# A change to a kernel

A Trainium2 kernel in raw Bass. Each change is traced through the code before it is run; then its result is given, and at the end why.

## The inputs

From the reference program:

~~~python
D_MODEL = 2048
BATCH = 1
SEQ = 256
DEPTH = 2
N_EVEN = (DEPTH + 1) // 2
N_ODD = DEPTH // 2
NORM_EPS = 1e-6
SSM_INNER = D_MODEL
SSM_HEADDIM = 64
SSM_HEADS = SSM_INNER // SSM_HEADDIM
SSM_GROUPS = 4
SSM_HEADS_PER_GROUP = SSM_HEADS // SSM_GROUPS
SSM_STATE = 128
SSM_CONV_WIDTH = 4
SSM_CHUNK = 128
SSM_CONV_DIM = SSM_INNER + 2 * SSM_GROUPS * SSM_STATE
CONF_WIDTH = D_MODEL // 2
CONF_CONV_WIDTH = 31
AB_IN = SSM_INNER + SSM_CONV_DIM + SSM_HEADS + 2 * CONF_WIDTH
AB_OUT = SSM_INNER + CONF_WIDTH
SC_WIDTH = D_MODEL // 2
SC_CONV_WIDTH = 3
NSA_HEAD_DIM = 128
NSA_HEADS = D_MODEL // NSA_HEAD_DIM
NSA_KV_HEADS = 4
NSA_GROUP = NSA_HEADS // NSA_KV_HEADS
CMP_BLOCK = 32
CMP_STRIDE = 16
SLC_BLOCK = 64
N_SELECT = 16
N_LOCAL = 2
WINDOW = 512
NSA_QBLOCK = 32
ROPE_THETA = 10000.0
NSA_Q = NSA_HEADS * NSA_HEAD_DIM
NSA_KV = NSA_KV_HEADS * NSA_HEAD_DIM
CD_IN = 3 * SC_WIDTH + NSA_Q + 6 * NSA_KV + 3 * NSA_HEADS
CD_OUT = SC_WIDTH + NSA_Q
FFN_CONV_WIDTH = 3
~~~

The reference program's inputs, by name, type and shape:

~~~text
x: float32 [1, 256, 2048]
positions: int32 [1, 256]
mix_norm: float32 [2, 2048]
ffn_norm: float32 [2, 2048]
final_norm: float32 [2048]
ab_w_in: float32 [1, 2048, 7200]
ssm_conv_w: float32 [1, 4, 3072]
ssm_conv_b: float32 [1, 3072]
ssm_dt_bias: float32 [1, 32]
ssm_a_log: float32 [1, 32]
ssm_d: float32 [1, 32]
ssm_norm: float32 [1, 2048]
conf_dw_w: float32 [1, 31, 1024]
conf_dw_b: float32 [1, 1024]
conf_ln_g: float32 [1, 1024]
conf_ln_b: float32 [1, 1024]
ab_w_out: float32 [1, 3072, 2048]
cd_w_in: float32 [1, 2048, 8240]
sc_conv_w: float32 [1, 3, 1024]
nsa_cmp_pe: float32 [1, 2, 32, 128]
nsa_cmp_w1: float32 [1, 2, 4096, 128]
nsa_cmp_w2: float32 [1, 2, 128, 128]
cd_w_out: float32 [1, 3072, 2048]
ffn_w_up: float32 [2, 2048, 11264]
ffn_conv_w: float32 [2, 3, 11264]
ffn_conv_b: float32 [2, 11264]
ffn_w_down: float32 [2, 5632, 2048]
~~~

## The kernel

This version passes the check below. Parts that the changes do not touch are left out, as marked.

~~~python
from contextlib import ExitStack
import numpy as np
import concourse.bass as bass
from concourse import mybir
F32 = mybir.dt.float32
F32R = mybir.dt.float32r
I32 = mybir.dt.int32
ACT = mybir.ActivationFunctionType
ALU = mybir.AluOpType
AXX = mybir.AxisListType.X
ds = bass.ds
P = 128
D = 2048
SEQ = 256
NT = SEQ // P
# ... lines 16 to 18 left out
CW = 512
RING = 4
# ... lines 21 to 29 left out
NSA_HEADS, KVH, HD = 16, 4, 128
SC = 1024
QC, KVC, GATEC = 3 * SC, 3 * SC + D, 3 * SC + D + 6 * KVH * HD
NGATE = 3 * NSA_HEADS
CB, CSTRIDE = 32, 16
NCMP = (SEQ - CB) // CSTRIDE + 1
SCALE = float(HD) ** -0.5
NEG = -1e30
# ... lines 38 to 42 left out
        self.unit, self.tile, self.groups, self.units, self.kt = unit, tile, groups, units, kt
        self.unit_end, self.tile_end = unit + groups * units, tile + 4 * groups
# ... lines 45 to 47 left out
    spans, unit, tile = {}, 0, 0
# ... lines 49 to 51 left out
        unit, tile = spans[name].unit_end, spans[name].tile_end
    for layer in range(2):
# ... lines 54 to 59 left out
SPANS = plan()
def kt_at(unit):
    return next((s.kt for s in SPANS.values() if s.unit <= unit < s.unit_end), 4)
def ahead(e, step, n, offsets=(2, 3, 4, 5)):
    kts = [kt_at(e + k) for k in offsets]
# ... lines 65 to 85 left out
V_GROUPS = (3, 5)
# ... lines 87 to 99 left out
    count, last, waiting = 0, [0, 0], None
    for q in range(1, CONF_LAST + 1):
        for slot in range(5 if q == CONF_LAST else 4):
# ... lines 103 to 120 left out
CONF_PRODUCTS, CONF_MULTIPLIES, CONF_ADDS, CONF_ADDED, CONF_OPS = conf_rows()
HALF_ROWS = sum(len(CONF_ACT[q]) for q in range(1, 4))
# ... lines 123 to 129 stand in the diff
    first = 6.28125
# ... lines 131 to 145 left out
def build(nc, x, positions, inv_freq, mix_norm, ffn_norm, final_norm, ab_w_in, ssm_conv_w, ssm_conv_b,
# ... lines 147 to 150 left out
    with stack:
# ... lines 152 to 154 left out
        def at(name, offset, shape, dtype):
            return nc.alloc_sbuf_tensor_at(name, shape, dtype, offset=base + offset)
# ... lines 157 to 163 left out
        places = {}
# ... lines 165 to 168 left out
        U = take("norm_in", [P, DT, 2 * SEQ], F32R)
        Y = take("mixed", [P, 24, 2 * SEQ], F32R)
# ... lines 171 to 173 left out
        SG = take("gate", [P, 4, SEQ], F32)
        BC = take("bc", [P, 8, SEQ], F32)
        CA = take("ca", [P, 8, SEQ], F32)
        PAR = take("params", [P, PTILES * P], F32)
        IDENT = take("ident", [P, P], F32)
# ... lines 179 to 181 left out
        IDENT_R = at("ident_r", places["tri"], [P, P], F32R)
        MASK_R = at("causal", places["ust"], [P, P], F32R)
# ... lines 184 to 188 left out
        CMPM = take("cmp_mask", [P, NT, NCMP], F32)
        CMP1 = take("cmp_keep", [P, NT, NCMP], F32)
        SMALL = take("small", [P, 672], F32)
        ZX = at("zx", places["mixed"], [P, 24, 2 * SEQ], F32)
# ... lines 193 to 198 left out
        CP = at("conf_pad", places["mixed"] + 32768, [P, 8, CONF_PAD], F32)
        CE = at("c_exp", places["mixed"] + 41984, [P, HPG * P], F32)
        ST = at("state", places["mixed"] + 46080, [P, HPG * HP], F32)
        CBM = at("cb_masked", places["mixed"] + 48128, [P, 2, P], F32)
        WS_RAW = at("ws_raw", places["bc"], [P, DT, NGATE], F32)
        WS_TAIL = at("ws_tail", places["bc"], [P, DT, NGATE], F32R)
        WS_HEAD = at("ws_head", places["bc"] + 4 * DT * NGATE, [P, DT, NGATE], F32R)
        XDT = at("x_dt", places["rstd"], [P, NT, HPG * HP], F32)
        BTOK = at("b_tok", places["sin"], [P, STATE], F32)
# ... lines 208 to 217 stand in the diff
        OST = at("out_stage", places["norm_in"] + 16384, [P, NT, D], F32)
# ... lines 219 to 227 left out
        RVAR, RSQ, RNEW, RTOK = (SMALL[:, 664 + 2 * i:666 + 2 * i] for i in range(4))
# ... lines 229 to 239 left out
        POSI = at("pos_i", places["small"] + 4 * 384, [P, SEQ], I32)
        GT = SMALL[:, 0:96]
        MX, SUMS, FAC = SMALL[:, 96:104], SMALL[:, 104:112], SMALL[:, 112:120]
# ... lines 243 to 249 stand in the diff
        par_first, par_landed, misc_landed = sem("par_first"), sem("par_landed"), sem("misc_landed")
# ... lines 251 to 256 left out
        ws_landed, w1_landed, w2_landed = sem("ws_landed"), sem("w1_landed"), sem("w2_landed")
# ... lines 258 to 260 left out
        cols_done = sem("cols_done")
        half_copied = sem("half_copied")
        bank_read = sem("bank_read")
# ... lines 264 to 279 left out
        y_ready = sem("y_ready")
# ... lines 281 to 291 left out
        pos_landed, conf_heads, xs_scaled, d_skip_ready = (
            sem(n) for n in ("pos_landed", "conf_heads", "xs_scaled", "d_skip_ready"))
        conv_in, gates_in, gates_ready = sem("conv_in"), sem("gates_in"), sem("gates_ready")
        gates_summed, gates_scaled = sem("gates_summed"), sem("gates_scaled")
# ... lines 296 to 306 stand in the diff
        def col(name, i=0):
# ... lines 308 to 334 left out
        def _(sp):
# ... lines 336 to 338 left out
            def load_group(weights, s4, units, kt, column, begin=0):
                for u in range(begin, units):
                    if not (isinstance(s4, int) and s4 == 0 and u < RING):
                        sp.wait_ge(cols_done, s4 * (4 * RING) + 4 * (u - RING + 1))
                    src = weights[u * kt * P:(u + 1) * kt * P, column].rearrange("(k p) n -> p k n", p=P)
                    dst = WRAW[:, u % RING, 0:kt * CW].rearrange("p (k n) -> p k n", k=kt)
                    sp.dma_start(dst, src).then_inc(raw_landed[u % RING], 16)
            def load_unit(weights, s4, slot, u, kt, column):
                sp.wait_ge(cols_done, s4 * (4 * RING) + 4 * (slot - RING + 1))
                src = weights[u * kt * P:(u + 1) * kt * P, column].rearrange("(k p) n -> p k n", p=P)
                dst = WRAW[:, slot, 0:kt * CW].rearrange("p (k n) -> p k n", k=kt)
                sp.dma_start(dst, src).then_inc(raw_landed[slot], 16)
            def load_groups(weights, s, first, n, column):
                step, a = s.units // RING, s.unit // RING + first * (s.units // RING)
                if n > 2:
                    with sp.Fori(0, n) as i:
                        load_group(weights, i * step + a, s.units, s.kt, ds(i * CW + column, CW))
                else:
                    for i in range(n):
                        load_group(weights, i * step + a, s.units, s.kt, ds(i * CW + column, CW))
            def load_mlp(layer):
                up, down = ffn_w_up[layer], ffn_w_down[layer]
                for b, (h0, n) in enumerate(CHUNKS):
                    s = SPANS[f"up{layer}{b}"]
                    with sp.Fori(0, n // 4) as i:
# ... lines 364 to 369 stand in the diff
                    else:
# ... lines 371 to 391 left out
            load_groups(ab_w_out[0], SPANS["out0"], 0, 4, 0)
# ... lines 393 to 408 stand in the diff
            for j in range(2 * NT):
                t, half = j // 2, ds((j % 2) * (D // 2), D // 2)
                sp.wait_ge(store_ready if j % 2 == 0 else out_read, 2 * (t + 1))
# ... lines 412 to 414 left out
        def _(pool):
            steps = [0]
            def link(ins):
                steps[0] += 1
                ins.then_inc(pool_step, 1)
                pool.wait_ge(pool_step, steps[0])
# ... lines 421 to 453 left out
            pool.wait_ge(bank_read, SPANS["out0"].tile + 4)
            pool.tensor_copy(IDENT_R[:, :], IDENT[:, :]).then_inc(mask_ready, 1)
            link(pool.memset(MASK_R[:, :].bitcast(F32), 0.0))
            pool.affine_select(out=MASK_R[:, :], in_=MASK_R[:, :].bitcast(F32), compare_op=ALU.is_ge, fill=NEG,
                               base=0, pattern=[[-1, P]], channel_multiplier=1).then_inc(mask_ready, 1)
            pool.wait_ge(fg_landed, 16)
            for i in range(3):
                part = slice(i * CW, (i + 1) * CW)
                for t in range(NT):
                    pool.wait_ge(bank_read, SPANS["down12"].tile + 4 * i + 2 * (t + 1))
                    pool.tensor_tensor(HG[:, t, part], H[:, t, part], FG[:, part], ALU.mult).then_inc(out_gained, 1)
        @block.scalar
        def _(act):
# ... lines 467 to 470 left out
            def link(ins):
                steps[0] += 1
                ins.then_inc(act_step, 1)
                act.wait_ge(act_step, steps[0])
            def heads(s4, off, kt=4):
                act.wait_ge(raw_landed[off % RING], s4 * 16 + 16 * (off // RING + 1))
                act.activation(WHEAD[:, off % RING, 0:kt * CW], WRAW[:, off % RING, 0:kt * CW], ACT.Copy)\
                   .then_inc(heads_ready, 1)
# ... lines 479 to 588 left out
            def row_group(s, e, i, kts, norm=None, gain=None, late=False):
                if norm is not None and not kts:
                    row_squares(norm, s, i)
                for k, kt in enumerate(kts):
                    heads(e // RING, k + 2, kt)
                    if k == (1 if late else 0) and norm is not None:
                        row_squares(norm, s, i)
                    if k == (2 if late else 1) and gain is not None:
                        if i == 3:
                            root(norm)
                        turned_heads(norm, i, gain)
# ... lines 600 to 772 left out
            def v_rows(q, e):
                j = 16 + 4 * V_GROUPS.index(q)
                for t in range(NT):
                    act.wait_ge(cols_done, e * 4 - 4 + 2 * (t + 1))
                    act.activation(ZX[:, j:j + 4, SEQ + t * P:SEQ + (t + 1) * P],
                                   bank[t][:, :].rearrange("p (g d) -> p g d", g=KVH), ACT.Copy, scale=RTOK[:, t:t + 1])\
# ... lines 779 to 787 stand in the diff
                act.activation(KC0, bank[5][:, 0:KVH * NCMP], ACT.Copy).then_inc(kc_ready, 1)
                act.activation(KSW[0:64, :], bank[5][64:128, 0:KVH * NCMP], ACT.Copy).then_inc(kc_ready, 1)
# ... lines 790 to 797 stand in the diff
                    v_rows(q, e)
# ... lines 799 to 807 stand in the diff
                        act.activation(SG[0:64, c, :], YP[64:128, c, 3:3 + SEQ], ACT.Copy).then_inc(swap_ready, 1)
                        act.activation(SG[64:128, c, :], YP[0:64, c, 3:3 + SEQ], ACT.Copy).then_inc(swap_ready, 1)
                if q in (12, 13):
                    for c in range(4):
                        j = 4 * (q - 12) + c
# ... lines 813 to 821 stand in the diff
# ... lines 822 to 834 left out
# ... lines 835 to 880 stand in the diff
# ... lines 881 to 883 left out
            for t in range(NT):
                act.wait_ge(rstd_ready, 4 + t)
                act.wait_ge(out_gained, 6)
                for i in range(2):
                    part = slice(i * CW, (i + 1) * CW)
                    act.activation(OST[:, t, part], HG[:, t, part], ACT.Copy, scale=RTOK[:, t:t + 1]).then_inc(store_ready, 1)
        @block.vector
        def _(dve):
            steps = [0]
            def link(ins):
                steps[0] += 1
                ins.then_inc(dve_step, 1)
                dve.wait_ge(dve_step, steps[0])
            def tails(n, off, kt=4):
                dve.wait_ge(heads_ready, n + off + 1)
                dve.tensor_tensor(WTAIL[:, off % RING, 0:kt * CW], WRAW[:, off % RING, 0:kt * CW],
                                  WHEAD[:, off % RING, 0:kt * CW].bitcast(F32), ALU.subtract).then_inc(tails_ready, 1)
# ... lines 901 to 1214 left out
            def row_group(s, e, i, kts, norm=None, gain=None, late=False):
                if not late:
                    for t in range(NT):
                        row_add(s, e, i, t)
                for k, kt in enumerate(kts):
                    tails(e, k + 2, kt)
                    if late and k == 1:
                        for t in range(NT):
                            row_add(s, e + 2, i, t)
                    if k == 0 and gain is not None and i == 3:
                        variance(norm)
                    if k == (3 if late else 1) and gain is not None:
                        turned_tails(norm, i, gain)
                        if i == 3:
                            norm_factor(norm)
# ... lines 1230 to 1314 left out
            def blocks(i):
                if i:
                    dve.wait_ge(h1_done, i)
                for g in range(KVH):
                    toks = ZX[:, 8 + 4 * i + g, SEQ:2 * SEQ].rearrange("p (m r) -> p r m", r=CSTRIDE)
                    for a in range(CB // CSTRIDE):
                        l = slice(a * CSTRIDE, (a + 1) * CSTRIDE)
                        c0 = PARAMS["pe"][0] + i * CB + a * CSTRIDE
                        dve.tensor_tensor(BLK[:, l, g * NCMP:(g + 1) * NCMP], toks[:, :, a:a + NCMP],
                                          PAR[:, c0:c0 + CSTRIDE].unsqueeze(2).to_broadcast([P, CSTRIDE, NCMP]),
                                          ALU.add).then_inc(blk_ready, 1)
            def y_c_tails(q):
                dve.wait_ge(yc_head, q - 13)
# ... lines 1328 to 1336 stand in the diff
                    dst = lambda c: CA[:, 4 * (q - 10) + c, :]
                else:
                    dst = data
                if q == 0:
                    factors_copied(2)
# ... lines 1342 to 1349 stand in the diff
                    dve.wait_ge(tables_ready, 2)
# ... lines 1351 to 1372 left out
                if q in (14, 15):
                    for c in range(4):
                        j = 4 * (q - 14) + c
# ... lines 1376 to 1384 stand in the diff
                    dve.tensor_tensor(GTT[0:NGATE, :], bank[4][0:NGATE, 0:SEQ], RSTD[0:NGATE, :], ALU.mult)\
# ... lines 1386 to 1390 left out
                if q == COMPRESS[1] + 1:
# ... lines 1392 to 1396 left out
                    link(dve.tensor_tensor(by_head(KSW), by_head(KSW), at_ends(SIN), ALU.mult))
# ... lines 1398 to 1452 stand in the diff
        @block.tensor
        def _(pe):
            def product_group(unit, tile, s, rhs, ready=None, free=FREE_BELOW, after=None):
# ... lines 1456 to 1475 left out
            def product(name, rhs, ready=None, begin=0, end=None, free=None, after=None):
                s = SPANS[name]
                end = s.groups if end is None else end
                if free is not None:
                    product_group(s.unit + s.units * begin, s.tile + 4 * begin, s, rhs, ready, free, after)
                    begin += 1
# ... lines 1482 to 1488 stand in the diff
                               ready[1] + (u + 1) * s.kt if ready[2] else ready[1])
                for t in range(NT):
                    if u == 0:
                        pe.wait_ge(bank_read, s.tile + 4 * i + free[t])
                    dst = bank[banks[t]][:, :]
# ... lines 1494 to 1509 stand in the diff
                s = SPANS[name]
                for pos, (i, u) in enumerate(TURNS_OF_TWO):
                    row_unit(s, i, u, s.unit + pos, lhs, (2 * i, 2 * i + 1), (-5, -4) if i else (-3, -2), ready)
                    if pos == 6 and norm is not None:
                        turn_rows(norm, s, 0)
# ... lines 1515 to 1528 stand in the diff
# ... lines 1529 to 1536 left out
            def turn_behind(n, s, i):
                def go(u):
                    if u == 0:
                        turn_rows(n, s, i)
                return go
            def norm_behind(n, s):
                def go(u):
                    if u == 0:
                        turn_rows(n, s, 3)
                    if u == 2:
                        pe.wait_ge(rstd_ready, n)
                        pe.wait_ge(u_ready, DT * n + 12)
                        for t in range(NT):
                            mm = pe.matmul(bank[5][:, t * P:(t + 1) * P], RTOK[:, t:t + 1].to_broadcast([P, P]), IDENT[:, :],
                                           start=True, stop=True)
                        mm.then_inc(rstd_spread, 1)
# ... lines 1553 to 1752 left out
            def mlp(layer):
                for b, (h0, n) in enumerate(CHUNKS):
# ... lines 1755 to 1759 left out
                    ready = (hid_ready, layer * FT + h0, True)
# ... lines 1761 to 1765 left out
            product("in1", U, (u_ready, 2 * DT, True), 0, 1, FREE_AFTER_ROWS, norm_behind(2, SPANS["down02"]))
# ... lines 1767 to 1773 stand in the diff
                mm.then_inc(h1_done, 1)
# ... lines 1775 to 1789 left out
            pe.matmul(bank[5][:, 0:KVH * NCMP], W2[:, 0:P], S1K, start=True, stop=True).then_inc(kc_done, 1)
            compress(1)
# ... lines 1792 to 1858 stand in the diff
        "ab_w_out", "cd_w_in", "sc_conv_w", "nsa_cmp_pe", "nsa_cmp_w1", "nsa_cmp_w2", "cd_w_out",
# ... lines 1860 to 1878 left out
~~~

## The check

Each version is built for the chip and then run in the instruction-level simulator with its race detector on. The run must end, and the outputs must be finite and agree with the reference within bounds. A version can fail by a data race, a semaphore race, a deadlock, NaN or inf, wrong values, a read of memory that it has not written, or a refusal by the build. The simulator fills memory that was never written with NaN and refuses most reads of bytes that still belong to an earlier tile. The race detector takes semaphore waits and drains, with what follows from them, as order. Queue order serves between TensorE's matmuls and transposes, except in the row-tile case below; on another engine it does not order a compute instruction's write after an earlier compute instruction's read, whatever the distance. It also counts as data races, when nothing orders them, two engines on one PSUM bank and 32-partition quadrant, reads included; two matmuls from different row tiles of one tiling mode into one bank and quadrant; and two Pool instructions in which different Q7 cores both read or both write the same 16 partitions, the cores being counted from each operand's start partition. A wait on an engine's compute instruction covers its earlier compute instructions. Most reads of SBUF or PSUM bytes last written under another tensor's name are refused, padding included.

## Change 1, to the kernel above

~~~diff
--- before.py
+++ after.py
@@ -123,7 +123,11 @@
 COMPRESS = (3, 5, 7)
 FREE_BELOW, FREE_AFTER_ROWS, FREE_AFTER_V = (-3, -2, -1, 0), (-4, -4, -2, 0), (-2, 0, 0, 0)
 CONSTS = 8
+SLOT_GROUP, SLOTS = 9, NSA_HEADS + 3
+CMP_AT = (768, 800)
+OUT1_ORDER = (3, 4, 5, 6, 7, 0, 1, 2)
 TURNS_OF_TWO = ((0, 0), (0, 1), (1, 0), (1, 1), (0, 2), (0, 3), (1, 2), (1, 3))
+W1_PIECES = 4
 ROUNDER = float(1.5 * 2 ** 23)
 PI = 3.1415925
 def _turn_parts():
@@ -208,10 +212,11 @@
         LATS = (at("la_tri", places["gate"], [P, HPG * P], F32), at("la_tri2", places["half"], [P, HPG * P], F32))
         DEC = (ZX[:, 8:12, 0:SEQ], ZX[:, 12:16, 0:SEQ])
         XD2 = ZX[:, 12:14, 0:SEQ]
-        VTOK = at("v_tok", places["norm_in"], [P, NT, 8, HD], F32)
-        PROB = at("prob", places["norm_in"] + 8192, [P, 3, 528], F32)
-        PT = at("prob_t", places["norm_in"] + 16384, [P, 2, 512], F32)
-        PTC = at("prob_tc", places["norm_in"] + 20480, [P, 2, P], F32)
+        PROB = at("prob", places["mixed"], [P, 2, 816], F32)
+        PT = at("prob_t", places["mixed"] + 6528, [P, 6 * P], F32)
+        PTC = at("prob_tc", places["mixed"] + 9600, [P, P], F32)
+        VG = at("v_kept", places["mixed"] + 10112, [P, 2, SEQ], F32)
+        VCT = at("v_cmp", places["mixed"] + 12160, [P, KVH * HD], F32)
         W1 = at("w1", places["mixed"], [P, CB, HD], F32)
         BLK = at("blk", places["ca"], [P, CB, KVH * NCMP], F32)
         HG = at("h_gained", places["norm_in"], [P, NT, D], F32)
@@ -243,7 +248,14 @@
         KCR = SMALL[:, 128:188]
         S1K, KSW, KC0 = SMALL[:, 192:252], SMALL[:, 256:316], SMALL[:, 320:380]
         W2 = SQ[:, :]
-        VCT = SG[0:NCMP, 2:4, :].rearrange("p a b -> p (a b)")
+        def keys_of(t, r):
+            first = 2 * r * P + 256 if t else r * P
+            return slice(first, first + P * (t + 1))
+        def v_tokens(r, g, kb):
+            part = slice(kb * P, (kb + 1) * P)
+            if r == 0 and g >= 2:
+                return VG[:, g - 2, part]
+            return ZX[:, 16 + 4 * r + g, SEQ + kb * P:SEQ + (kb + 1) * P]
         bank = [stack.enter_context(nc.psum_tensor(f"bank{i}", [P, 512], F32)) for i in range(8)]
         def sem(name):
             return stack.enter_context(nc.semaphore(name))
@@ -296,11 +308,10 @@
         dt_in, dt_exp = sem("dt_in"), sem("dt_exp")
         yc_ready, yc_head, o_head = sem("yc_ready"), sem("yc_head"), sem("o_head")
         swap_ready, kv_ready = sem("swap_ready"), sem("kv_ready")
-        vt_ready = sem("vt_ready")
         blk_ready, h1_done, s1_ready, kc_done, kc_ready, vc_ready = (sem(n) for n in (
             "blk_ready", "h1_done", "s1_ready", "kc_done", "kc_ready", "vc_ready"))
-        s_done, s_read, mx_ready, p_ready, pn_ready, pt_done, pt_read, o_done, o_read = (sem(n) for n in (
-            "s_done", "s_read", "mx_ready", "p_ready", "pn_ready", "pt_done", "pt_read", "o_done", "o_read"))
+        slot_done, s_read, mx_ready, p_ready, pn_ready, pt_read = (sem(n) for n in (
+            "slot_done", "s_read", "mx_ready", "p_ready", "pn_ready", "pt_read"))
         out_gained, fg_landed, out_read = sem("out_gained"), sem("fg_landed"), sem("out_read")
         store_ready = sem("store_ready")
         tap1_mlp, mask_ready = sem("tap1_mlp"), sem("mask_ready")
@@ -364,6 +375,10 @@
                         for half in range(2):
                             load_group(up, i * 2 + s.unit // RING + half, 4, 4,
                                        ds(i * CW + h0 * P + half * FF, CW))
+                    if (layer, b) == (0, 1):
+                        sp.dma_start(POSI[:, :], positions[0:1, :].to_broadcast([P, SEQ])).then_inc(pos_landed, 16)
+                        sp.dma_start(WS_RAW[:, :, :], cd_w_in[0][:, GATEC:GATEC + NGATE].rearrange("(k p) n -> p k n", p=P))\
+                          .then_inc(ws_landed, 16)
                     rows, s = down[h0 * P:(h0 + n) * P, :], SPANS[f"down{layer}{b}"]
                     if b < len(CHUNKS) - 1:
                         load_groups(rows, s, 0, 4, 0)
@@ -393,16 +408,27 @@
             load_mlp(0)
             s = SPANS["in1"]
             w = cd_w_in[0]
-            sp.dma_start(POSI[:, :], positions[0:1, :].to_broadcast([P, SEQ])).then_inc(pos_landed, 16)
-            sp.dma_start(WS_RAW[:, :, :], w[:, GATEC:GATEC + NGATE].rearrange("(k p) n -> p k n", p=P))\
-              .then_inc(ws_landed, 16)
             load_groups(w, s, 0, 2, KVC)
-            sp.dma_start(W1[:, :, :], nsa_cmp_w1[0, 0].rearrange("(l d) o -> d l o", d=HD)).then_inc(w1_landed, 16)
-            load_groups(w, s, 2, 4, KVC + 2 * CW)
+            def compress_weights(i, piece):
+                part = slice(piece * (CB // W1_PIECES), (piece + 1) * (CB // W1_PIECES))
+                sp.dma_start(W1[:, part, :], nsa_cmp_w1[0, i].rearrange("(l d) o -> d l o", d=HD)[:, part, :])\
+                  .then_inc(w1_landed, 16)
+            for q in range(2, 6):
+                for u in range(4):
+                    load_group(w, s.unit // RING + q, u + 1, 4, ds(KVC + q * CW, CW), u)
+                    if q == 2:
+                        compress_weights(0, u)
+                    if q == 5:
+                        if u == 0:
+                            sp.wait_ge(h1_done, 1)
+                        compress_weights(1, u)
             load_groups(w, s, 6, 4, QC)
             load_groups(w, s, 10, 4, SC)
             load_groups(w, s, 14, 2, 0)
-            load_groups(cd_w_out[0], SPANS["out1"], 0, 4, 0)
+            s = SPANS["out1"]
+            for i in range(s.groups):
+                for u in range(s.units):
+                    load_unit(cd_w_out[0], s.unit // RING + 2 * i + u // RING, u % RING, OUT1_ORDER[u], s.kt, ds(i * CW, CW))
             sp.wait_ge(y_ready, 5 + 2 + NSA_HEADS)
             sp.dma_start(FG[:, :], final_norm.rearrange("(a n) -> a n", a=1).to_broadcast([P, D])).then_inc(fg_landed, 16)
             load_mlp(1)
@@ -779,9 +805,6 @@
                        .then_inc(bank_read, 2)
             def compress_silu(i):
                 act.wait_ge(h1_done, i + 1)
-                if i == 0:
-                    act.dma_start(W1[:, :, :], nsa_cmp_w1[0, 1].rearrange("(l d) o -> d l o", d=HD))\
-                       .then_inc(w1_landed, 16)
                 act.activation(S1K, bank[4][:, 0:KVH * NCMP], ACT.Silu).then_inc(s1_ready, 1)
             def compressed_k():
                 act.wait_ge(kc_done, 1)
@@ -790,8 +813,36 @@
                 act.activation(KSW[64:128, :], bank[5][0:64, 0:KVH * NCMP], ACT.Copy).then_inc(kc_ready, 1)
             def compressed_v():
                 act.wait_ge(kc_done, 2)
-                act.wait_ge(kv_ready, 4 * 6 + 1)
-                act.activation(VCT, bank[5][0:NCMP, 0:KVH * HD], ACT.Copy).then_inc(vc_ready, 1)
+                for p in (0, 32):
+                    act.activation(VCT[p:p + NCMP, :], bank[5][p:p + NCMP, 0:KVH * HD], ACT.Copy).then_inc(vc_ready, 1)
+                act.wait_ge(bank_read, SPANS["in1"].tile + 4 * V_GROUPS[1] + 4)
+                act.activation(VG[:, :, :], ZX[:, 18:20, SEQ:2 * SEQ], ACT.Copy).then_inc(vc_ready, 1)
+            def turned_read(n):
+                act.wait_ge(slot_done, n + 1)
+                if 0 <= n - 2 < NSA_HEADS:
+                    act.activation(PT[:, 0:2 * P], bank[4][:, 2 * P:4 * P], ACT.Copy).then_inc(pt_read, 1)
+                    for p in (0, 32):
+                        act.activation(PTC[p:p + NCMP, :], bank[7][p:p + NCMP, 2 * P:3 * P], ACT.Copy).then_inc(pt_read, 1)
+                if 0 <= n - 3 < NSA_HEADS:
+                    act.activation(Y[:, 8 + n - 3, 0:SEQ], bank[7][:, 0:SEQ], ACT.Copy).then_inc(o_head, 1)
+                if 0 <= n - 2 < NSA_HEADS:
+                    act.activation(PT[:, 2 * P:6 * P], bank[6][:, :], ACT.Copy).then_inc(pt_read, 1)
+            def exponentials(n):
+                if n >= NSA_HEADS:
+                    return
+                act.wait_ge(mx_ready, n + 1)
+                for t in range(NT):
+                    cmp_part = PROB[:, n % 2, CMP_AT[t]:CMP_AT[t] + NCMP]
+                    nk = P * (t + 1)
+                    branches = ((cmp_part, cmp_part), (PROB[:, n % 2, keys_of(t, 0)], bank[4 + t][:, 0:nk]),
+                                (PROB[:, n % 2, keys_of(t, 1)], bank[4 + t][:, nk:2 * nk]))
+                    for k, (probs, scores) in enumerate(branches):
+                        act.activation(probs, scores, ACT.Exp, bias=MX[:, 4 * t + k:4 * t + k + 1], scale=SCALE,
+                                       accum_out=SUMS[:, 4 * t + k:4 * t + k + 1]).then_inc(p_ready, 1)
+            def attention_part(n):
+                if 0 <= n < SLOTS:
+                    turned_read(n)
+                    exponentials(n)
             for q in range(s.groups):
                 e = s.unit + 4 * (q + 1)
                 if q in V_GROUPS:
@@ -799,9 +850,9 @@
                 else:
                     copy_halves(e)
                 kts = ahead(e, 0, 1)
-                last = q == s.groups - 1
-                if not last:
-                    heads(e // RING, 2, kts[0])
+                slot = 4 * (q - SLOT_GROUP) + 3
+                attention_part(slot)
+                heads(e // RING, 2, kts[0])
                 if q in (2, 4, 6, 7, 8, 9):
                     for c in range(4):
                         act.wait_ge(scaled, plain_in1(q) + c + 1)
@@ -813,9 +864,9 @@
                         act.wait_ge(conv_in, j + 1)
                         act.activation(ACC[:, c, :], YP[:, c, 3:3 + SEQ], ACT.Copy,
                                        scale=col("sc_w", 2 * 8 + j)).then_inc(tap0, 1)
-                if not last:
-                    heads(e // RING, 3, kts[1])
+                heads(e // RING, 3, kts[1])
                 if q in (14, 15):
+                    act.wait_ge(slot_done, SLOTS)
                     act.wait_ge(yc_ready, 4 * (q - 13))
                     act.activation(Y[:, 4 * (q - 14):4 * (q - 14) + 4, 0:SEQ], ACC[:, :, :], ACT.Copy)\
                        .then_inc(yc_head, 1)
@@ -835,46 +886,15 @@
                 if q == COMPRESS[1] + 1:
                     compressed_k()
                     compress_silu(1)
-                if q == 10:
+                if q == 7:
                     compressed_v()
-                if q < s.groups - 1:
-                    heads(e // RING, 4, kts[2])
-                    heads(e // RING, 5, kts[3])
-            act.wait_ge(cols_done, 4 * s.unit_end)
-            act.wait_ge(bank_read, s.tile + 4 * V_GROUPS[1] + 4)
-            for k in range(4):
-                j, t = 16 + 4 * (k // 2), k % 2
-                act.activation(VTOK[:, t, j - 16:j - 12, :], ZX[:, j:j + 4, SEQ + t * P:SEQ + (t + 1) * P], ACT.Copy)\
-                   .then_inc(vt_ready, 1)
-            last = NSA_HEADS * NT
-            for n in range(last + 5):
-                if n in (5, 9):
-                    heads(e // RING, n // 4 + 1, kts[n // 4 - 1])
-                if 2 <= n < last + 2:
-                    m = n - 2
-                    blocks = 2 * (m % NT + 1)
-                    act.wait_ge(pt_done, m + 1)
-                    if m >= 2:
-                        act.wait_ge(o_done, m - 1)
-                    act.activation(PT[:, m % 2, 0:blocks * P], bank[4 + m % 2][:, 0:blocks * P], ACT.Copy).then_inc(pt_read, 1)
-                    act.activation(PTC[0:NCMP, m % 2, :], bank[3 - m % 2][0:NCMP, P:2 * P], ACT.Copy).then_inc(pt_read, 1)
-                if n < last:
-                    b, p3, nk = n % 2, n % 3, P * (n % NT + 1)
-                    act.wait_ge(mx_ready, n + 1)
-                    if n >= 3:
-                        act.wait_ge(pt_done, n - 2)
-                    branches = ((PROB[:, p3, 512:512 + NCMP], PROB[:, p3, 512:512 + NCMP]),
-                                (PROB[:, p3, 0:nk], bank[b][:, 0:nk]),
-                                (PROB[:, p3, SEQ:SEQ + nk], bank[b][:, SEQ:SEQ + nk]))
-                    for r, (probs, scores) in enumerate(branches):
-                        act.activation(probs, scores, ACT.Exp, bias=MX[:, 4 * b + r:4 * b + r + 1], scale=SCALE,
-                                       accum_out=SUMS[:, 4 * b + r:4 * b + r + 1]).then_inc(p_ready, 1)
-                if n >= 6 and n % NT == 0:
-                    h = n // NT - 3
-                    act.wait_ge(o_done, NT * (h + 1))
-                    act.activation(Y[:, 8 + h, 0:SEQ], bank[6 + h % 2][:, 0:SEQ], ACT.Copy).then_inc(o_head, 1)
+                attention_part(slot + 1)
+                heads(e // RING, 4, kts[2])
+                attention_part(slot + 2)
+                heads(e // RING, 5, kts[3])
+                attention_part(slot + 3)
             e = SPANS["out1"].unit
-            for k in range(4, 10):
+            for k in range(6, 10):
                 heads(e // RING, k, kt_at(e + k))
             out_projection(1)
             mlp(1)
@@ -1328,9 +1348,50 @@
                 y = Y[:, 4 * (q - 14):4 * (q - 14) + 4, :]
                 dve.tensor_tensor(y[:, :, SEQ:2 * SEQ], ACC[:, :, :], y[:, :, 0:SEQ].bitcast(F32), ALU.subtract)\
                    .then_inc(y_ready, 1)
+            def six(a):
+                return a.rearrange("p (t r) -> p t r", t=NT)[:, :, 0:3]
+            def maxima(n):
+                if not 0 <= n < SLOTS:
+                    return
+                dve.wait_ge(slot_done, n + 1)
+                if n < NSA_HEADS:
+                    pr = PROB[:, n % 2, :]
+                    dve.tensor_reduce(MX[:, 5:7], bank[5][:, :].rearrange("p (r k) -> p r k", r=2), AXX, ALU.max)
+                if n >= 2:
+                    dve.wait_ge(pt_read, 4 * min(n - 1, NSA_HEADS) - 1)
+                if n >= 3:
+                    dve.wait_ge(o_head, n - 2)
+                if n < NSA_HEADS:
+                    for t in range(NT):
+                        dve.tensor_tensor(pr[:, CMP_AT[t]:CMP_AT[t] + NCMP], bank[7][:, 3 * P + 16 * t:3 * P + 16 * t + NCMP],
+                                          CMPM[:, t, :], ALU.add).then_inc(s_read, 1)
+                    dve.tensor_reduce(MX[:, 1:3], bank[4][:, 0:2 * P].rearrange("p (r k) -> p r k", r=2), AXX, ALU.max)
+                    dve.wait_ge(s_read, 2 * (n + 1))
+                    dve.tensor_reduce(MX[:, 0:1], pr[:, CMP_AT[0]:CMP_AT[0] + NCMP], AXX, ALU.max)
+                    link(dve.tensor_reduce(MX[:, 4:5], pr[:, CMP_AT[1]:CMP_AT[1] + NCMP], AXX, ALU.max))
+                    dve.tensor_scalar(six(MX), six(MX), -SCALE, -NEG * 1e-6, ALU.mult, ALU.min).then_inc(mx_ready, 1)
+                if n >= 3:
+                    y = Y[:, 8 + n - 3, :]
+                    dve.tensor_tensor(y[:, SEQ:2 * SEQ], bank[7][:, 0:SEQ], y[:, 0:SEQ].bitcast(F32),
+                                      ALU.subtract).then_inc(y_ready, 1)
+            def weighted(n):
+                if not 0 <= n < NSA_HEADS:
+                    return
+                dve.wait_ge(gates_ready, 1)
+                dve.wait_ge(p_ready, 6 * (n + 1))
+                link(dve.tensor_scalar(SUMS[:, 0:1], SUMS[:, 0:1], 0.5, None, ALU.max))
+                link(dve.reciprocal(six(FAC), six(SUMS)))
+                link(dve.tensor_tensor(six(FAC), six(FAC), GT.rearrange("p (t g) -> p t g", t=NT)[:, :, 3 * n:3 * n + 3], ALU.mult))
+                for t in range(NT):
+                    for k in range(2):
+                        pr = PROB[:, n % 2, keys_of(t, k)]
+                        dve.tensor_scalar(pr, pr, FAC[:, 4 * t + 1 + k:4 * t + 2 + k], None, ALU.mult).then_inc(pn_ready, 1)
+                    pr = PROB[:, n % 2, CMP_AT[t]:CMP_AT[t] + NCMP]
+                    dve.scalar_tensor_tensor(out=pr, in0=pr, scalar=FAC[:, 4 * t:4 * t + 1], in1=CMP1[:, t, :],
+                                             op0=ALU.mult, op1=ALU.mult).then_inc(pn_ready, 1)
             ropes = 0
             for q in range(s.groups):
-                e, last = s.unit + 4 * (q + 1), q == s.groups - 1
+                e, slot = s.unit + 4 * (q + 1), 4 * (q - SLOT_GROUP) + 3
                 if q in kv_slot:
                     dst = lambda c: ZX[:, kv_slot[q] + c, SEQ:2 * SEQ]
                 elif q in (10, 11):
@@ -1342,8 +1403,9 @@
                 if q not in V_GROUPS:
                     read_banks(plain_in1(q), s.tile + 4 * q, dst)
                 kts = ahead(e, 0, 1)
-                if not last:
-                    tails(e, 2, kts[0])
+                maxima(slot)
+                tails(e, 2, kts[0])
+                weighted(slot)
                 if q == 0:
                     rotary_angles()
                 if q == 2:
@@ -1376,9 +1438,8 @@
                         dve.wait_ge(taps_done, conv_base + j + 1)
                         dve.wait_ge(scaled, plain_in1(q) + c + 1)
                         dve.tensor_tensor(ACC[:, c, :], data(c), CA[:, j, :], ALU.mult).then_inc(yc_ready, 1)
-                if not last:
-                    tails(e, 3, kts[1])
-                if q == 14:
+                tails(e, 3, kts[1])
+                if q in (14, 15):
                     y_c_tails(q)
                 if q == 2:
                     dve.wait_ge(gates_summed, 1)
@@ -1398,55 +1459,16 @@
                     link(dve.tensor_tensor(by_head(KCR), by_head(KC0), at_ends(COS), ALU.mult))
                     link(dve.tensor_tensor(KCR, KCR, KSW, ALU.add))
                     dve.tensor_copy(KC0, KC0).then_inc(kv_ready, 1)
-                if not last:
-                    tails(e, 4, kts[2])
-                    tails(e, 5, kts[3])
-            dve.wait_ge(gates_ready, 1)
-            items = NSA_HEADS * NT
-            def branches(a, nk):
-                return a.rearrange("p (r k) -> p r k", r=2)[:, :, 0:nk]
-            for n in range(items + 5):
-                if n in (6, 10):
-                    tails(e, n // 4 + 1, kts[n // 4 - 1])
-                if n < items:
-                    b, t = n % 2, n % NT
-                    nk = P * (t + 1)
-                    p3 = PROB[:, n % 3, :]
-                    if n >= 3:
-                        dve.wait_ge(pt_done, n - 2)
-                    dve.wait_ge(s_done, n + 1)
-                    dve.tensor_tensor(p3[:, 512:512 + NCMP], bank[2 + b][:, 0:NCMP], CMPM[:, t, :], ALU.add).then_inc(s_read, 1)
-                    dve.tensor_reduce(MX[:, 4 * b + 1:4 * b + 3], branches(bank[b][:, :], nk), AXX, ALU.max)
-                    dve.wait_ge(s_read, n + 1)
-                    link(dve.tensor_reduce(MX[:, 4 * b:4 * b + 1], p3[:, 512:512 + NCMP], AXX, ALU.max))
-                    dve.tensor_scalar(MX[:, 4 * b:4 * b + 3], MX[:, 4 * b:4 * b + 3], -SCALE, -NEG * 1e-6,
-                                      ALU.mult, ALU.min).then_inc(mx_ready, 1)
-                if 1 <= n <= items:
-                    m = n - 1
-                    b, (h, t) = m % 2, divmod(m, NT)
-                    nk = P * (t + 1)
-                    dve.wait_ge(p_ready, 3 * (m + 1))
-                    f = FAC[:, 4 * b:4 * b + 3]
-                    if t == 0:
-                        link(dve.tensor_scalar(SUMS[:, 4 * b:4 * b + 1], SUMS[:, 4 * b:4 * b + 1], 0.5, None, ALU.max))
-                    link(dve.reciprocal(f, SUMS[:, 4 * b:4 * b + 3]))
-                    link(dve.tensor_tensor(f, f, GT[:, t * NGATE + 3 * h:t * NGATE + 3 * h + 3], ALU.mult))
-                    for r in range(2):
-                        pr = PROB[:, m % 3, r * SEQ:r * SEQ + nk]
-                        dve.tensor_scalar(pr, pr, FAC[:, 4 * b + 1 + r:4 * b + 2 + r], None, ALU.mult).then_inc(pn_ready, 1)
-                    pr = PROB[:, m % 3, 512:512 + NCMP]
-                    dve.scalar_tensor_tensor(out=pr, in0=pr, scalar=FAC[:, 4 * b:4 * b + 1], in1=CMP1[:, t, :],
-                                             op0=ALU.mult, op1=ALU.mult).then_inc(pn_ready, 1)
-                if n == 3:
-                    y_c_tails(q)
-                if n >= 6 and n % NT == 0:
-                    h = n // NT - 3
-                    dve.wait_ge(o_head, h + 1)
-                    y = Y[:, 8 + h, :]
-                    dve.tensor_tensor(y[:, SEQ:2 * SEQ], bank[6 + h % 2][:, 0:SEQ], y[:, 0:SEQ].bitcast(F32),
-                                      ALU.subtract).then_inc(y_ready, 1)
+                maxima(slot + 1)
+                tails(e, 4, kts[2])
+                weighted(slot + 1)
+                maxima(slot + 2)
+                tails(e, 5, kts[3])
+                weighted(slot + 2)
+                maxima(slot + 3)
+                weighted(slot + 3)
             e = SPANS["out1"].unit
-            for k in range(4, 10):
+            for k in range(6, 10):
                 tails(e, k, kt_at(e + k))
             out_projection(1)
             mlp(1)
@@ -1482,7 +1504,7 @@
                 if end > begin:
                     with pe.Fori(begin, end) as i:
                         product_group(i * s.units + s.unit, i * 4 + s.tile, s, rhs)
-            def row_unit(s, i, u, at, lhs, banks, free, ready=None):
+            def row_unit(s, i, u, at, lhs, banks, free, ready=None, order=range(8)):
                 pe.wait_ge(tails_ready, at + 1)
                 if ready is not None:
                     pe.wait_ge(ready[0], ready[1](u) if callable(ready[1]) else
@@ -1494,16 +1516,16 @@
                     for k in range(s.kt):
                         cols = slice(k * CW, (k + 1) * CW)
                         head, tail = WHEAD[:, at % RING, cols], WTAIL[:, at % RING, cols]
-                        row = u * s.kt + k
+                        row = order[u] * s.kt + k
                         x_h, x_t = lhs[:, row, t * P:(t + 1) * P], lhs[:, row, SEQ + t * P:SEQ + (t + 1) * P]
                         pe.matmul(dst, x_h, head, start=u == 0 and k == 0, stop=False)
                         pe.matmul(dst, x_h, tail, start=False, stop=False)
                         mm = pe.matmul(dst, x_t, head, start=False, stop=u == s.units - 1 and k == s.kt - 1)
                         if k >= s.kt - 2:
                             mm.then_inc(cols_done, 1)
-            def row_group(s, i, lhs, banks, free, ready=None, after=None):
+            def row_group(s, i, lhs, banks, free, ready=None, after=None, order=range(8)):
                 for u in range(s.units):
-                    row_unit(s, i, u, s.unit + i * s.units + u, lhs, banks, free, ready)
+                    row_unit(s, i, u, s.unit + i * s.units + u, lhs, banks, free, ready, order)
                     if after:
                         after(u)
             def row_product_by_twos(name, lhs, ready, norm):
@@ -1515,14 +1537,14 @@
                 for i in (2, 3):
                     row_group(s, i, lhs, (2 * (i % 2), 2 * (i % 2) + 1), (-5, -4),
                               after=turn_behind(norm, s, i - 1) if norm is not None else None)
-            def row_product(name, lhs, ready=None, norm=None, after=None):
+            def row_product(name, lhs, ready=None, norm=None, after=None, order=range(8)):
                 s = SPANS[name]
                 for i in range(s.groups):
                     if i == 0:
-                        row_group(s, i, lhs, (0, 1), (-3, -2), ready, after)
+                        row_group(s, i, lhs, (0, 1), (-3, -2), ready, after, order)
                     else:
                         row_group(s, i, lhs, (2 * (i % 2), 2 * (i % 2) + 1), (-5, -4),
-                                  after=turn_behind(norm, s, i - 1) if norm is not None else None)
+                                  after=turn_behind(norm, s, i - 1) if norm is not None else None, order=order)
             def turn_rows(n, s, i):
                 pe.wait_ge(bank_read, s.tile + 4 * i + 4)
                 pe.wait_ge(u_ready, DT * n + 4 * (i - 1) if i >= 2 else DT * n)
@@ -1767,7 +1789,7 @@
             product("in1", U, None, 1, 2)
             gate_product()
             def compress(i):
-                pe.wait_ge(w1_landed, 16 * (i + 1))
+                pe.wait_ge(w1_landed, 16 * W1_PIECES * (i + 1))
                 pe.wait_ge(blk_ready, 8 * (i + 1))
                 for l in range(CB):
                     mm = pe.matmul(bank[4][:, 0:KVH * NCMP], W1[:, l, :], BLK[:, l, :], start=l == 0, stop=l == CB - 1)
@@ -1792,67 +1814,72 @@
             product("in1", U, None, V_GROUPS[1] + 1, COMPRESS[2] + 1, FREE_AFTER_V)
             pe.wait_ge(s1_ready, 2)
             pe.wait_ge(kc_ready, 3)
-            for g in range(KVH):
-                mm = pe.matmul(bank[5][0:NCMP, g * HD:(g + 1) * HD], S1K[:, g * NCMP:(g + 1) * NCMP],
-                               W2[:, P:2 * P], start=True, stop=True)
+            for p in (0, 32):
+                for g in range(KVH):
+                    mm = pe.matmul(bank[5][p:p + NCMP, g * HD:(g + 1) * HD], S1K[:, g * NCMP:(g + 1) * NCMP],
+                                   W2[:, P:2 * P], start=True, stop=True)
             mm.then_inc(kc_done, 1)
-            product("in1", U, None, COMPRESS[2] + 1, SPANS["in1"].groups)
-            pe.wait_ge(vc_ready, 1)
-            pe.wait_ge(kv_ready, 4 * 6 + 1)
-            pe.wait_ge(bank_read, SPANS["in1"].tile_end)
-            items = NSA_HEADS * NT
-            for n in range(items + 3):
-                if n < items:
-                    b, (h, t) = n % 2, divmod(n, NT)
-                    g = h // (NSA_HEADS // KVH)
-                    if n == 0:
-                        pe.wait_ge(mask_ready, 2)
-                    if n >= 2:
-                        pe.wait_ge(s_read, n - 1)
-                        pe.wait_ge(p_ready, 3 * (n - 1))
-                    if n >= 3:
-                        pe.wait_ge(pt_read, 2 * (n - 2))
-                    qh = ZX[:, 8 + h, t * P:(t + 1) * P]
-                    nk = P * (t + 1)
-                    scores = bank[b][:, :].rearrange("p (r k) -> p r k", r=2)
-                    pe.matmul(scores[:, :, 0:nk], qh, BC[:, 2 * g:2 * g + 2, 0:nk], start=True, stop=False)
-                    pe.matmul(scores[:, :, nk - P:nk], IDENT_R[:, :], MASK_R[:, :].unsqueeze(1).to_broadcast([P, 2, P]),
-                              start=False, stop=True)
-                    pe.matmul(bank[2 + b][:, 0:NCMP], qh, KCR[:, g * NCMP:(g + 1) * NCMP], start=True, stop=True)\
-                      .then_inc(s_done, 1)
-                if 2 <= n < items + 2:
+            product("in1", U, None, COMPRESS[2] + 1, SLOT_GROUP)
+            def attention_slot(n):
+                done = None
+                if n >= 1:
+                    pe.wait_ge(s_read, 2 * min(n, NSA_HEADS))
+                    pe.wait_ge(p_ready, 6 * min(n, NSA_HEADS) - 3)
+                if n >= 3:
+                    pe.wait_ge(pt_read, 4 * min(n - 2, NSA_HEADS))
+                if n >= 4:
+                    pe.wait_ge(y_ready, 5 + n - 3)
+                if n == 0:
+                    pe.wait_ge(mask_ready, 2)
+                    pe.wait_ge(vc_ready, 3)
+                if n < NSA_HEADS:
+                    g = n // (NSA_HEADS // KVH)
+                    pe.wait_ge(kv_ready, 13 + 4 * g)
+                    for t in range(NT):
+                        if n >= 1 and t == 1:
+                            pe.wait_ge(p_ready, 6 * n)
+                        qh, nk = ZX[:, 8 + n, t * P:(t + 1) * P], P * (t + 1)
+                        scores = bank[4 + t][:, 0:2 * nk].rearrange("p (r k) -> p r k", r=2)
+                        pe.matmul(scores, qh, BC[:, 2 * g:2 * g + 2, 0:nk], start=True, stop=False)
+                        pe.matmul(scores[:, :, nk - P:nk], IDENT_R[:, :], MASK_R[:, :].unsqueeze(1).to_broadcast([P, 2, P]),
+                                  start=False, stop=True)
+                        done = pe.matmul(bank[7][:, 3 * P + 16 * t:3 * P + 16 * t + NCMP], qh, KCR[:, g * NCMP:(g + 1) * NCMP],
+                                         start=True, stop=True)
+                if 0 <= n - 3 < NSA_HEADS:
+                    g = (n - 3) // (NSA_HEADS // KVH)
+                    for t in range(NT):
+                        o_t = bank[7][:, t * P:(t + 1) * P]
+                        for k in range(2):
+                            for kb in range(t + 1):
+                                at = (2 + 2 * k + kb if t else k) * P
+                                pe.matmul(o_t, v_tokens(k, g, kb), PT[:, at:at + P], start=k == 0 and kb == 0, stop=False)
+                        rows = slice(32 * t, 32 * t + NCMP)
+                        done = pe.matmul(o_t, VCT[rows, g * HD:(g + 1) * HD], PTC[rows, :], start=False, stop=True)
+                if 0 <= n - 2 < NSA_HEADS:
                     m = n - 2
-                    b, t = m % 2, m % NT
-                    pe.wait_ge(pn_ready, 3 * (m + 1))
-                    pe.wait_ge(s_read, min(m + 2, items))
-                    if m == 0:
-                        pe.wait_ge(vt_ready, 4)
-                    if m >= 2:
-                        pe.wait_ge(pt_read, 2 * (m - 1))
-                    i = 0
-                    for r in range(2):
-                        for kb in range(t + 1):
-                            pe.transpose(bank[4 + b][:, i * P:(i + 1) * P],
-                                         PROB[:, m % 3, r * SEQ + kb * P:r * SEQ + (kb + 1) * P], IDENT[:, :])
-                            i += 1
-                    pe.transpose(bank[3 - b][0:NCMP, P:2 * P], PROB[:, m % 3, 512:512 + NCMP], IDENT[:, :]).then_inc(pt_done, 1)
-                if n >= 3:
-                    m = n - 3
-                    b, (h, t) = m % 2, divmod(m, NT)
-                    g = h // (NSA_HEADS // KVH)
-                    o_t = bank[6 + h % 2][:, t * P:(t + 1) * P]
-                    pe.wait_ge(pt_read, 2 * (m + 1))
-                    if h >= 2 and t == 0:
-                        pe.wait_ge(y_ready, 5 + 2 + h - 1)
-                    i = 0
-                    for r in range(2):
-                        for kb in range(t + 1):
-                            pe.matmul(o_t, VTOK[:, kb, 4 * r + g, :], PT[:, b, i * P:(i + 1) * P],
-                                      start=i == 0, stop=False)
-                            i += 1
-                    pe.matmul(o_t, VCT[:, g * HD:(g + 1) * HD], PTC[0:NCMP, b, :], start=False, stop=True)\
-                      .then_inc(o_done, 1)
-            row_product("out1", Y, (y_ready, 5 + 2 + NSA_HEADS, False), 3)
+                    pe.wait_ge(pn_ready, 6 * (m + 1))
+                    for t in range(NT):
+                        for k in range(2):
+                            for kb in range(t + 1):
+                                first = keys_of(t, k).start + kb * P
+                                dst = bank[6][:, (2 * k + kb) * P:(2 * k + kb + 1) * P] if t else \
+                                    bank[4][:, (2 + k) * P:(3 + k) * P]
+                                pe.transpose(dst, PROB[:, m % 2, first:first + P], IDENT[:, :])
+                        done = pe.matmul(bank[7][32 * t:32 * t + NCMP, 2 * P:3 * P],
+                                         PROB[:, m % 2, CMP_AT[t]:CMP_AT[t] + NCMP], IDENT[:, :], start=True, stop=True)
+                done.then_inc(slot_done, 1)
+            def slots_of(q):
+                def go(u):
+                    n = 4 * (q - SLOT_GROUP) + u
+                    if n < SLOTS:
+                        attention_slot(n)
+                return go
+            s = SPANS["in1"]
+            for q in range(SLOT_GROUP, SLOT_GROUP + 5):
+                product_group(s.unit + s.units * q, s.tile + 4 * q, s, U, after=slots_of(q))
+            product("in1", U, None, SLOT_GROUP + 5, s.groups)
+            row_product("out1", Y, (y_ready, lambda u: 5 + NSA_HEADS if u < 5 else 5 + NSA_HEADS + 2, True), 3,
+                        order=OUT1_ORDER)
             mlp(1)
 _INS = ["x", "positions", "inv_freq", "mix_norm", "ffn_norm", "final_norm", "ab_w_in", "ssm_conv_w", "ssm_conv_b",
         "ssm_dt_bias", "ssm_a_log", "ssm_d", "ssm_norm", "conf_dw_w", "conf_dw_b", "conf_ln_g", "conf_ln_b",
~~~

### Trace

1. The hunks in order.
- Constants: SLOT_GROUP 9, SLOTS 19, CMP_AT, OUT1_ORDER, W1_PIECES.
- PROB, PT, PTC, VG and VCT go to `places["mixed"]`, and VTOK goes. `keys_of` and `v_tokens` are new.
- `slot_done` replaces `s_done`, `pt_done`, `o_done`; `vt_ready` goes.
- SP: POSI and WS_RAW load inside mlp(0), W1 in four pieces, out1 through `load_unit` in a new order.
- ACT: VCT on two quadrants, VG, `turned_read`, `exponentials`, heads also at the last q.
- DVE: `maxima`, `weighted`, tails also at the last q.
- PE: `order`, a two-quadrant compressed V, `attention_slot` on banks 4 to 7 inside in1 groups 9 to 13.

2. Bytes. PROB is 2*816*4 = 6528, PT 3072 to 9600, PTC 512 to 10112, VG 2048 to 12160, VCT 2048 to 14208. A ZX or Y row is 2048 bytes, so rows 0 to 6 are covered. W1 has 16384 bytes there. Can VCT be written while W1 is read? ACT waits `kc_done, 2`, which PE raises after compress(1). Y rows 0 to 7 are written by y_c at q 14 and 15, behind `act.wait_ge(slot_done, SLOTS)`, and DVE's half follows `yc_head`. PROB index: t=1 keys end at 768, and 800+15 = 815 < 816.

3. V in ZX row 16+4r+g against Y row 8+n, written in slot n+3. PE last reads group g in slot 4g+6.
- r=0: g=0 is read to slot 6 and row 16 written in 11; g=1 to 10, written in 12; g=2 to 14, but written in 13; g=3 to 18, written in 14. The last two use VG.
- r=1: g=2 to 14, written in 17; g=3 to 18, row 23 written in slot 18 after `slot_done` 19.

VG[:, g-2] comes from ZX 18:20 before slot 0, by `vc_ready, 3` (two VCT, one VG).

4. PE slot order. Slot 0 needs mask_ready 2, vc_ready 3 and kv_ready 13, which is two key groups (8), compressed K (1) and the first query group (4). Slot 12 needs 25, the old total. Slot 3 waits s_read 6, p_ready 15 then 18, pt_read 4: ACT gives four pt_read at slot 2. Slot 4 waits y_ready 6, given by maxima(3). Slot 18 waits s_read 32, p_ready 93, pt_read 64, y_ready 20; DVE gives 5+15 = 20 at maxima(17). `done` is set in slot 18 by the head 15 output. Nothing here lacks a producer.

5. PSUM conflicts between engines. In slot n DVE reads bank 5 while ACT reads 4, then 7, then 6. DVE touches 4 and 7 only after `pt_read` 4(n-1)-1, the third of ACT's four (bank 4 and both PTC), and after `o_head` n-2, which ends ACT's bank 7 read. At n=2 that is pt_read 3. At n=18 the wait is 63, already met, and o_head 16 guards. ACT's exponentials read 4 and 5 after mx_ready, while DVE reads only 7. PE writes bank 4 after p_ready 6n-3 and bank 5 after 6n. Slot 17 waits only 93, yet writes no bank 5, and slot 17's bank 4 writes need just the t=0 exponentials. Bank 6 is covered by pt_read.

6. SBUF reuse. PROB[n%2] is written by maxima(n) after slot_done n+1, hence after the transposes of n-2. PT is read in slot n and rewritten after slot_done n+1. SUMS: exponentials(n+1) wait on mx_ready n+2, and maxima(n+1) follows weighted(n) on DVE. MX[:, 5:7] in slot n comes after slot_done, hence after p_ready 6n. FAC: the link on the SUMS maximum precedes the reciprocal, which orders the older reads. Each of these has a wait.

7. Layout. Bank 4 columns 256:512 go to PT 0:256, k at k*P. Bank 6 (2k+kb)P goes to (2+2k+kb)P, the same as `at`. PTC rows 0 and 32 match VCT rows 0 and 32. Scores for t=0 take 0:128 and 128:256, as the exponentials read. Clearing bits: every group in banks 4, 6 and 7 ends before the next `start=True` there. The first o_t matmul has start; later starts only clear bits, and by the PSUM page of the Trainium skill the data stays.

8. Row tiles. `VCT[rows...]` for t=0 uses partitions 0:15, for t=1 32:47, both into bank 7 over all quadrants. Are these two row tiles of one mode unordered? Between them stand four matmuls with K=128 from `v_tokens`, which occupy every row group, so they are not neighbours in one mode. Each full matmul is in queue order with both sides, so an order follows through them; whether the detector takes it through a mode change is not printed. Slot n's t=1 against slot n+1's t=0 has slot_done, ACT/DVE and y_ready between. The transposes have K=128 and use column tiles only. This stays the main doubt.

9. Deadlock over weights. At q, ACT and DVE prepare e+2, e+3, then e+4 after slot+1, e+5 after slot+2. Slot+1 follows group q+1 u=0, slot+2 u=1, both prepared in q-1; slot+3 follows u=2 (e+2). PE slot+2 needs pn_ready of slot, and weighted(slot) precedes. DVE `tails(e, 2)` needs ACT's heads, which come after exponentials(slot), which need only maxima(slot). At q=12 slots 15 to 18 end. At q=15 e is out1.unit: k 2 to 5, then 6 to 9. Unit +4 needs out1 u=0, whose y_ready 21 is met by then; k=9 needs u=5 and 23, and `y_c_tails(15)` precedes `tails(e, 4)`. No cycle.

10. out1 order. kt = 24/8 = 3. u=0..4 read rows 9 to 23, all heads; u=5..7 rows 0 to 8 with y_c. `load_unit` puts OUT1_ORDER[u] in slot u%4, and PE takes `order[u] * s.kt + k`. They agree. DVE makes the 16 attention increments before the two y_c ones, so 21 means the heads.

11. W1. Piece u of i=0 follows the load of group 2 unit u, which waits on group 1 unit u, so the MLP's reads are over. The second set follows h1_done 1; compress(0) stands before group 4 on PE, so SP is not stuck. Waits are 64 and 128, full totals. POSI takes SMALL columns 384:640 and WS_RAW the bc region, now during mlp(0); the users of those bytes in that MLP are left out, so nothing is held against it.

12. Compressed V: K=128, output partitions 0:15 and 32:47, legal column tiles. Bank 5 is free by kc_ready 3, and slot 0 rewrites it after vc_ready 3. `MX`, `SUMS`, `FAC` as `six` are [P, 2, 3], matching GT's slice.

13. Weighing. No fault was followed to its end. The riskiest new access is the row-tile-32 matmul into bank 7, closed by the full-array `v_tokens` matmuls between; next is the early POSI/WS_RAW load. The forecast is a pass, with a data race as the alternative.

Verdict before the run: it passes the check (chance of passing: 73 in 100).

### Result

The version failed with a data race.

~~~text
PsumBankConflict: PSUM bank conflict (core 0): PE WRITE(bank7) and the earlier PE WRITE(bank7) both use PSUM bank 7, partitions 0-31, and nothing orders them: the earlier instruction is PE instruction #8899 and engine PE is only synchronized with PE instructions through #8858. PSUM collision: two Tensor Engine matmuls from different row tiles (stationary operands at SBUF partitions 0 and 32, tiling mode 32x128) write the same PSUM bank quadrant (partitions 0-127 and 0-127) without ordering. The PE array runs different row tiles of one tiling mode concurrently; on trn2 this is NRT error 1004 (PSUM_COLLISION) at 4 or more fp32 columns per matmul and silently wrong sums at 1-2 columns.
Prior Instruction I-17476 :  PE Matmult out=[dt.float32@bank7_set:[[512, 128], [1, 128]]] in=[dt.float32@prob_tc_96_set:[[128, 15], [1, 128]], dt.float32@v_cmp_98_set:[[512, 15], [1, 128]]] start_tensor_calc=False stop_tensor_calc=True tile_size=(32, 128) tile_position=(0, 0) 
Current Instruction I-17481 :  PE Matmult out=[dt.float32@bank7_set+128:[[512, 128], [1, 128]]] in=[dt.float32@prob_tc_96_set+4096:[[128, 15], [1, 128]], dt.float32@v_cmp_98_set+16384:[[512, 15], [1, 128]]] start_tensor_calc=False stop_tensor_calc=True tile_size=(32, 128) tile_position=(32, 0) 
~~~

## Trying a fix

Step 8 names it: I-17476 reads `VCT`/`PTC` rows 0 to 14, I-17481 rows 32 to 46, both writing bank 7. The K=128 matmuls between give no order. Putting both `PTC` operands on row tile 0 needs no new PSUM columns; transposes keep their quadrants.

~~~diff
--- before.py
+++ after.py
@@ -215,5 +215,5 @@
         PROB = at("prob", places["mixed"], [P, 2, 816], F32)
         PT = at("prob_t", places["mixed"] + 6528, [P, 6 * P], F32)
-        PTC = at("prob_tc", places["mixed"] + 9600, [P, P], F32)
+        PTC = at("prob_tc", places["mixed"] + 14208, [P, 2, P], F32)
         VG = at("v_kept", places["mixed"] + 10112, [P, 2, SEQ], F32)
         VCT = at("v_cmp", places["mixed"] + 12160, [P, KVH * HD], F32)
@@ -822,6 +822,6 @@
                 if 0 <= n - 2 < NSA_HEADS:
                     act.activation(PT[:, 0:2 * P], bank[4][:, 2 * P:4 * P], ACT.Copy).then_inc(pt_read, 1)
-                    for p in (0, 32):
-                        act.activation(PTC[p:p + NCMP, :], bank[7][p:p + NCMP, 2 * P:3 * P], ACT.Copy).then_inc(pt_read, 1)
+                    for t in range(NT):
+                        act.activation(PTC[0:NCMP, t, :], bank[7][32 * t:32 * t + NCMP, 2 * P:3 * P], ACT.Copy).then_inc(pt_read, 1)
                 if 0 <= n - 3 < NSA_HEADS:
                     act.activation(Y[:, 8 + n - 3, 0:SEQ], bank[7][:, 0:SEQ], ACT.Copy).then_inc(o_head, 1)
@@ -1854,6 +1854,5 @@
                                 at = (2 + 2 * k + kb if t else k) * P
                                 pe.matmul(o_t, v_tokens(k, g, kb), PT[:, at:at + P], start=k == 0 and kb == 0, stop=False)
-                        rows = slice(32 * t, 32 * t + NCMP)
-                        done = pe.matmul(o_t, VCT[rows, g * HD:(g + 1) * HD], PTC[rows, :], start=False, stop=True)
+                        done = pe.matmul(o_t, VCT[0:NCMP, g * HD:(g + 1) * HD], PTC[0:NCMP, t, :], start=False, stop=True)
                 if 0 <= n - 2 < NSA_HEADS:
                     m = n - 2
~~~

Both compressed-value matmuls now use row tile 0, so queue order serves between them. `PTC` spans 14208 to 15232, inside the 16384 bytes that W1 leaves free before slot 0. The ACT copy moves partitions 32 to 46 down to 0, as `compressed_k` already moves halves; `pt_read` still rises by four. The second copy in `VCT` goes unread, harmlessly. Later slots, first reached now, could hide another fault. A pass is likelier. Chance of passing: 77 in 100.

The patched version passed the check.

The pass confirms that reading both compressed operands from partition 0 removes the reported pair, and that the later slots, with `PTC` at 14208, also pass; the patched version was not run on a chip. This cures the fault, adds no wait and keeps the slots inside in1. `PTC` grows by 512 bytes per partition and leaves its old 512 bytes at 9600 unused. The p = 32 products now serve only the second `VCT` copy, which nothing reads. Both could go, with `vc_ready` counted to 2.

## Why change 1 failed

The deciding rule is the stated check: queue order serves between TensorE's matmuls and transposes, except between two matmuls from different row tiles of one tiling mode into one PSUM bank and quadrant. The PSUM page of the Trainium skill gives the hazard.

Before the change, `VCT` and `PTC[0:NCMP, b, :]` both began at partition 0 for both t, so the two products shared a row tile.

Chip harm is unclear (not run): full-array matmuls lie between.

The trace in hindsight. Step 8 found the exact pair, kept it as the main doubt, and yet said "Each full matmul is in queue order with both sides, so an order follows through them". That chain was assumed.

The check excepts different row tiles of one tiling mode in one bank and quadrant from queue order, and the two writes are compared directly. A full-array matmul between them is neither a semaphore wait nor a drain. Listing the waits between the t = 0 and t = 1 output products in `attention_slot` gives none: the waits on `s_read`, `p_ready` (two of them), `pt_read`, `y_ready` and `kv_ready`, with those of slot 0 on `mask_ready` and `vc_ready`, all stand earlier in the slot, and `pn_ready` comes after.

Step 13 then named those full-array matmuls as what closes the access, although step 8 had admitted that the detector's view was unsettled. The recounts of slots, semaphore values and bytes in steps 2 to 5 and 9 to 11 hold.

To carry over. When a change puts two matmuls on different row tiles of one tiling mode and their outputs share a PSUM bank and a quadrant, look for a semaphore wait or a drain that orders them, and do not count the full-array matmuls between them as order.
